# A change to a kernel

A Trainium2 kernel in raw Bass. Each change is traced through the code before it is run; then its result is given, and at the end why.

## The inputs

From the reference program:

~~~python
D_MODEL = 2048
BATCH = 1
SEQ = 1024
DEPTH = 1
CHUNK = 64
EPS = 1e-6
NEG_INF = -1e30
A_HEADS = 6
A_DK = 128
A_DV = 128
A_QF = A_HEADS * A_DK
A_WIDTH = A_HEADS * A_DV
B_HEADS = 5
B_DH = 128
B_WIDTH = B_HEADS * B_DH
B_PREV_CHUNKS = 8
B_BAND = B_PREV_CHUNKS + 1
REL_CLIP = 128
C_HEADS = 5
C_DK = 64
C_DV = 128
C_QK = C_HEADS * C_DK
C_WIDTH = C_HEADS * C_DV
ROPE_BASE = 10000.0
D_MIX = A_WIDTH + B_WIDTH + C_WIDTH
SPLIT_SIZES = (A_QF, A_QF, A_WIDTH, A_WIDTH,
               B_WIDTH, B_WIDTH, B_WIDTH, B_WIDTH,
               C_QK, C_QK, C_WIDTH, C_WIDTH)
D_IN = 2 * A_QF + 2 * A_WIDTH + 4 * B_WIDTH + 2 * C_QK + 2 * C_WIDTH
kernel_name = "hybrid_hgrn2_bandattn_retention"
_drawn_inputs = setup_inputs
def setup_inputs(seed: int = 0) -> dict:
    key = jax.random.key(seed)
    ks = jax.random.split(key, 8)
    x = jax.random.normal(ks[0], (BATCH, SEQ, D_MODEL), jnp.float32)
    w_in = jax.random.normal(ks[1], (DEPTH, D_MODEL, D_IN), jnp.float32) * D_MODEL ** -0.5
    norm_gain = 1.0 + 0.05 * jax.random.normal(ks[2], (DEPTH, D_MODEL), jnp.float32)
    lb_logits = 0.5 * jax.random.normal(ks[3], (DEPTH, A_QF), jnp.float32)
    hgrn_norm_gain = 1.0 + 0.05 * jax.random.normal(ks[4], (DEPTH, A_DV), jnp.float32)
    rel_bias = 0.1 * jax.random.normal(ks[5], (DEPTH, B_HEADS, 2 * REL_CLIP + 1), jnp.float32)
    w_out = jax.random.normal(ks[6], (DEPTH, D_MIX, D_MODEL), jnp.float32) * D_MIX ** -0.5
    final_gain = 1.0 + 0.05 * jax.random.normal(ks[7], (D_MODEL,), jnp.float32)
    return {"x": x, "w_in": w_in, "norm_gain": norm_gain, "lb_logits": lb_logits,
            "hgrn_norm_gain": hgrn_norm_gain, "rel_bias": rel_bias, "w_out": w_out,
            "final_gain": final_gain}
def setup_inputs(seed=0):
    import zlib
    import numpy as np
    out = dict(_drawn_inputs(seed))
    spreads = {}
    factors = {'hgrn_norm_gain': 3.414, 'rel_bias': 29.628}
    for name, (base, spread) in spreads.items():
        noise = np.random.default_rng([zlib.crc32(name.encode()), seed]).standard_normal(out[name].shape)
        drawn = base * np.exp(spread * noise) if base else spread * noise
        out[name] = __import__('jax').numpy.asarray(drawn.astype(out[name].dtype))
    for name, factor in factors.items():
        out[name] = (out[name] * factor).astype(out[name].dtype)
    return out
~~~

## The kernel

This version passes the check below. Parts that the changes do not touch are left out, as marked.

~~~python
from contextlib import ExitStack
import numpy as np
import concourse.bass as bass
from concourse import mybir
F32 = mybir.dt.float32
F32R = mybir.dt.float32r
I8 = mybir.dt.int8
ALU = mybir.AluOpType
ACT = mybir.ActivationFunctionType
AX_X = mybir.AxisListType.X
P = 128
D_MODEL, SEQ = 2048, 1024
KB = D_MODEL // P
GRAN = 4
NG = KB // GRAN
BLK = SEQ // P
HALF = 512
EPS = 1e-6
NEG_INF = -1e30
SAFE = 40.0
A_HEADS, A_DK = 6, 128
B_HEADS, B_DH, B_BAND = 5, 128, 5
C_HEADS, C_DK = 5, 64
REL = 2 * 128 + 1
BAND = B_BAND * P
A0, B0, C0 = 0, A_HEADS, A_HEADS + B_HEADS
UNITS = A_HEADS + B_HEADS + C_HEADS
TA, TB = 0, 4 * A_HEADS
TC = TB + 4 * B_HEADS
TO = TC + 3 * C_HEADS
TILES = TO + D_MODEL // P
LEVELS = [64, 32, 16, 8, 4, 2, 1]
NL = len(LEVELS)
WIDE = 2
A_M0, A_M1 = 6, 7
B_M0, B_M1 = 1 + BLK, 2 * BLK
C_M0, C_M1 = 4, 3
M0_B, M1_B = A_HEADS * A_M0, A_HEADS * A_M1
M0_C, M1_C = M0_B + B_HEADS * B_M0, M1_B + B_HEADS * B_M1
M0_O = M0_C + C_HEADS * C_M0
def shape_tables():
    t = np.arange(P)
    ident = np.eye(P, dtype=np.float32)
    level = np.zeros((P, NL - WIDE, P), np.float32)
# ... lines 45 to 50 left out
    half = C_DK // 2
# ... lines 52 to 57 left out
    cos = np.tile(np.cos(ang).astype(np.float32).T, (4, 1))
    sin = np.tile(np.sin(ang).astype(np.float32).T, (4, 1))
# ... lines 60 to 69 left out
def build(nc, xT, w, gain, lbl, hgain, relb, fgain, ident_d, level_d, start_d, swap_d, rot_d, dec_d, outT):
    y_dram = nc.dram_tensor("y_scratch", (UNITS, P, SEQ), F32, kind="Internal").ap()
    rel_dram = nc.dram_tensor("rel_scratch", (B_HEADS, BAND + P), F32, kind="Internal").ap()
    with ExitStack() as ctx:
        def sb(name, shape, dt=F32):
            return ctx.enter_context(nc.sbuf_tensor(name, shape, dt))
        def sem(name):
            return ctx.enter_context(nc.semaphore(name))
        mv_hi = sb("mv_hi", [P, KB, SEQ], F32R)
        mv_lo = sb("mv_lo", [P, KB, SEQ], F32R)
        w_raw = [sb(f"w_raw{q}", [P, GRAN, P]) for q in range(NG)]
        w_hi = [sb(f"w_hi{q}", [P, GRAN, P], F32R) for q in range(NG)]
        w_lo = [sb(f"w_lo{q}", [P, GRAN, P], F32R) for q in range(NG)]
        arena = sb("arena", [P, 16, SEQ])
        rstd = sb("rstd", [P, SEQ])
        ident = sb("ident", [P, P])
        ones = sb("ones", [P, P])
        level = sb("level", [P, NL - WIDE, P], I8)
        gain_sb = sb("gain_sb", [P, KB])
        fgain_sb = sb("fgain_sb", [P, KB])
        hgain_sb = sb("hgain_sb", [P, 1])
        lb_all = sb("lb_all", [P, 4, A_HEADS])
        lb_now = sb("lb_now", [P, 4, 1])
# ... lines 93 to 95 left out
        row_inv = sb("row_inv", [P, 2, 1])
        wait_pad = sb("wait_pad", [P, 1])
        eps_sb = sb("eps_sb", [P, 1])
        def arr(n):
            return arena[:, n, :]
        relrow = arena[0:B_HEADS, 7, 0:REL]
        level_f32 = arena[:, 8, 0:(NL - WIDE) * P].rearrange("p (l t) -> p l t", l=NL - WIDE)
        start_f32 = arena[:, 9, 0:HALF]
        def blocks(n):
            return arena[:, n, :].rearrange("p (c t) -> p c t", c=BLK)
        T1, T2, T3, GATE, VT, V, Y = range(7)
        Q, K, B, LV0, LV1, SC, ST, KDT, QE = range(7, 16)
        BQ, BK, BP0, BP1, BT0, BT1, BIAS = range(7, 14)
        CQK, CK, CQD, CSC, CST, CKT, CCOS, CSIN, CDEC = range(7, 16)
        LV = [LV0, LV1]
        bias = arena[:, BIAS, 0:BAND]
        BP, BT = [BP0, BP1], [BT0, BT1]
# ... lines 113 to 115 left out
        prj = [ctx.enter_context(nc.psum_tensor(f"prj{n}", [P, SEQ], F32)) for n in range(2)]
        mix = [ctx.enter_context(nc.psum_tensor(f"mix{n}", [P, SEQ], F32)) for n in range(2)]
        def mixb(n):
            return mix[n][:, :].rearrange("p (c t) -> p c t", c=BLK)
        const_in = sem("const_in")
# ... lines 121 to 128 left out
        filled = [sem("mix0_filled"), sem("mix1_filled")]
        drained = [sem("mix0_drained"), sem("mix1_drained")]
        h_hi = sem("h_hi")
        ones_ready = sem("ones_ready")
# ... lines 133 to 146 left out
        silu_done = sem("silu_done")
# ... lines 148 to 153 left out
        z_under = sem("z_under")
        z_sum = sem("z_sum")
        logf_ready = sem("logf_ready")
        b_ready = sem("b_ready")
        k_ready = sem("k_ready")
        lb_copied = sem("lb_copied")
        lv_diff = sem("lv_diff")
        lv_exp = sem("lv_exp")
        lv_ready = sem("lv_ready")
        qe_exp = sem("qe_exp")
        qe_ready = sem("qe_ready")
        kd_diff = sem("kd_diff")
        kd_exp = sem("kd_exp")
        kd_ready = sem("kd_ready")
        end_ready = sem("end_ready")
        state_ready = sem("state_ready")
        osq_ready = sem("osq_ready")
        orms_ready = sem("orms_ready")
        y_ready = sem("y_ready")
        y_stored = sem("y_stored")
        bias_in = sem("bias_in")
        bias_ready = sem("bias_ready")
        p_max = sem("p_max")
# ... lines 177 to 195 left out
        XS = [T1, T2, T3, GATE]
        SQ = [VT, V]
        YS = [T3, CCOS, CSIN, VT]
        @block.sync
        def _(sp):
            def load_x(d):
                if d >= 4:
                    sp.wait_ge(h_lo, d - 3)
                    sp.wait_ge(sq_ready, d - 3)
                sp.dma_start(arr(XS[d % 4]), xT[d]).then_inc(x_in[d % 4], 16)
            def load_w(g, first=False):
                for q in range(NG):
                    if not first:
                        sp.wait_ge(w_split, g * NG + (q + 1 - NG))
                    sp.dma_start(w_raw[q][:], w[g, :, q]).then_inc(w_in[q], 16)
            sp.dma_start(gain_sb[:], gain).then_inc(gain_in, 16)
            load_x(0)
            load_x(1)
            load_w(0, first=True)
            for d in range(2, 4):
                load_x(d)
            sp.dma_start(ident[:], ident_d).then_inc(const_in, 16)
            sp.dma_start(level_f32, level_d).then_inc(const_in, 16)
            sp.dma_start(start_f32, start_d).then_inc(const_in, 16)
            sp.dma_start(fgain_sb[:], fgain).then_inc(const_in, 16)
            sp.dma_start(hgain_sb[:], hgain).then_inc(const_in, 16)
            sp.dma_start(lb_all[:, 3, :], lbl).then_inc(const_in, 16)
            sp.dma_start(relrow, relb).then_inc(const_in, 16)
            for d in range(4, 8):
                load_x(d)
            load_w(1)
            for d in range(8, KB):
                load_x(d)
            with sp.Fori(2, TILES) as g:
                load_w(g)
            for half in range(2):
                cols = slice(half * HALF, half * HALF + HALF)
                for c in range(KB):
                    sp.wait_ge(out_ready, half * KB + c + 1)
                    sp.dma_start(outT[c][:, cols], arr(c)[:, cols]).then_inc(out_stored, 16)
            sp.wait_ge(out_stored, 2 * 16 * KB)
            sp.wait_ge(y_stored, 16 * UNITS)
        @block.gpsimd
        def _(pool):
            nc.gpsimd.memset(ones[:], 1.0).then_inc(ones_ready, 1)
            nc.gpsimd.memset(eps_sb[:], EPS).then_inc(ones_ready, 1)
            pool.wait_ge(ones_ready, 1)
            def split(g, first=False):
                for q in range(NG):
                    pool.wait_ge(w_in[q], 16 * g + 16)
                    if not first:
                        pool.wait_ge(w_used, g * NG + (q + 1 - NG))
                    nc.gpsimd.tensor_tensor(w_hi[q][:], w_raw[q][:],
                                            ones[:, None, :].to_broadcast([P, GRAN, P]),
                                            ALU.mult).then_inc(w_hi_done, 1)
                    pool.wait_ge(w_hi_done, g * NG + q + 1)
                    nc.gpsimd.tensor_tensor(w_lo[q][:], w_raw[q][:], w_hi[q][:].bitcast(F32),
                                            ALU.subtract).then_inc(w_split, 1)
            split(0, first=True)
            with pool.Fori(1, TILES) as g:
                split(g)
        @block.tensor
        def _(pe):
            def nothing():
                pass
            def project(g, pair, free, stages, before=None):
                if free is not None:
                    pe.wait_ge(tile_evicted, free)
# ... lines 264 to 300 left out
            def project_last(g, pair, free, between):
                pe.wait_ge(tile_evicted, free)
                for half in range(2):
# ... lines 304 to 315 left out
                    last.then_inc(half_done, 1)
            def fill(n, before):
                pe.wait_ge(drained[n], before)
            def transposes(n, src, wait, value, before):
                pe.wait_ge(const_in, 112)
                pe.wait_ge(wait, value)
                fill(n, before)
                for c in range(BLK):
                    last = nc.tensor.transpose(mixb(n)[:, c, :], blocks(src)[:, c, :], ident[:])
                last.then_inc(filled[n], 1)
            def a_vtr(u):
                return transposes(0, VT, tile_evicted, 4 * u + 3, A_M0 * u + 4)
            def a_diag(u):
                def stage():
                    pe.wait_ge(silu_done, 2 * u + 1)
                    pe.wait_ge(k_ready, u + 1)
                    fill(1, A_M1 * u)
                    for c in range(BLK):
                        last = nc.tensor.matmul(mixb(1)[:, c, :], blocks(K)[:, c, :],
                                                blocks(Q)[:, c, :], start=True, stop=True)
                    last.then_inc(filled[1], 1)
                return stage
            def a_level(u, n):
                def stage():
                    m = n % 2
                    pe.wait_ge(lv_ready, 2 * (NL * u + n + 1))
                    fill(m, (A_M0 * u + n // 2) if m == 0 else (A_M1 * u + 1 + n // 2))
                    size = LEVELS[n]
                    for c in range(BLK):
                        if n < WIDE:
                            for early in range(0, P, 2 * size):
                                late = early + size
                                last = nc.tensor.matmul(
                                    mixb(m)[early:early + size, c, late:late + size],
                                    blocks(LV[n % 2])[:, c, early:early + size],
                                    blocks(LV[n % 2])[:, c, late:late + size], start=True, stop=True)
                        else:
                            last = nc.tensor.matmul(mixb(m)[:, c, :], blocks(LV[n % 2])[:, c, :],
                                                    blocks(LV[n % 2])[:, c, :], start=True, stop=True)
                    last.then_inc(filled[m], 1)
                return stage
            def a_kdtr(u):
                def stage():
                    transposes(1, T3, kd_ready, u + 1, A_M1 * u + 4)
                    a_vtr(u)
                return stage
            def a_state(u):
                def stage():
                    pe.wait_ge(drained[1], A_M1 * u + 5)
                    pe.wait_ge(drained[0], A_M0 * u + 5)
                    for c in range(BLK - 1):
                        last = nc.tensor.matmul(mixb(1)[:, c, :], blocks(KDT)[:, c, :],
                                                blocks(V)[:, c, :], start=True, stop=True)
                    last.then_inc(filled[1], 1)
                return stage
            def a_out(u):
                def stage():
                    pe.wait_ge(drained[1], A_M1 * u + 6)
                    pe.wait_ge(qe_ready, u + 1)
                    fill(0, A_M0 * u + 5)
                    for c in range(BLK):
                        last = nc.tensor.matmul(mixb(0)[:, c, :], blocks(V)[:, c, :],
                                                blocks(SC)[:, c, :], start=True, stop=(c == 0))
                        if c > 0:
                            last = nc.tensor.matmul(mixb(0)[:, c, :], blocks(ST)[:, c, :],
                                                    blocks(QE)[:, c, :], start=False, stop=True)
                    last.then_inc(filled[0], 1)
                return stage
            def sum_squares(n, value, before):
                def stage():
                    pe.wait_ge(osq_ready, value)
                    fill(n, before)
                    for half in range(2):
                        cols = slice(half * HALF, half * HALF + HALF)
                        last = nc.tensor.matmul(mix[n][:, cols], ones[:], arr(T2)[:, cols],
                                                start=True, stop=True)
                    last.then_inc(filled[n], 1)
                return stage
            def a_ss(u):
                return sum_squares(1, u + 1, A_M1 * u + 6)
            def b_scores(i, p):
                pe.wait_ge(tile_evicted, TB + 4 * i + 2)
                fill(0, M0_B + B_M0 * i + 1 + p)
                nk = min(p + 1, B_BAND)
                first = p + 1 - nk
                for lo in range(0, nk * P, HALF):
                    hi = min(nk * P, lo + HALF)
                    last = nc.tensor.matmul(mix[0][:, lo:hi], blocks(BQ)[:, p, :],
                                            arr(BK)[:, first * P + lo:first * P + hi],
                                            start=True, stop=True)
                last.then_inc(filled[0], 1)
            def b_ptr(i, p):
                pe.wait_ge(p_ready, BLK * i + p + 1)
                fill(1, M1_B + B_M1 * i + 2 * p)
                nk = min(p + 1, B_BAND)
                for j in range(nk):
                    last = nc.tensor.transpose(mixb(1)[:, j, :], blocks(BP[p % 2])[:, j, :], ident[:])
                last.then_inc(filled[1], 1)
            def b_pv(i, p):
                fill(1, M1_B + B_M1 * i + 2 * p + 1)
                nk = min(p + 1, B_BAND)
                for j in range(nk):
                    last = nc.tensor.matmul(mixb(1)[:, 5, :], blocks(V)[:, p + 1 - nk + j, :],
                                            blocks(BT[p % 2])[:, j, :], start=(j == 0),
                                            stop=(j == nk - 1))
                last.then_inc(filled[1], 1)
            def b_visit(i, n):
                def stage():
                    if n >= 2:
                        b_pv(i, n - 2)
                    if n < BLK:
                        b_scores(i, n)
                    if 1 <= n <= BLK:
                        b_ptr(i, n - 1)
                return stage
            def b_vtr(i):
                return lambda: transposes(0, VT, tile_evicted, TB + 4 * i + 3, M0_B + B_M0 * i)
            def c_swap(i):
                def stage():
                    pe.wait_ge(tile_evicted, TC + 3 * i + 1)
                    if isinstance(i, int) and i == 0:
                        pe.wait_ge(ctab_in, 48)
                    fill(0, M0_C + C_M0 * i)
                    for half in range(2):
                        cols = slice(half * HALF, half * HALF + HALF)
                        last = nc.tensor.matmul(mix[0][:, cols], swap, arr(T1)[:, cols],
                                                start=True, stop=True)
                    last.then_inc(filled[0], 1)
                return stage
            def c_ktr(i):
                return lambda: transposes(1, CQK, c_rot, i + 1, M1_C + C_M1 * i)
            def c_vtr(i):
                return lambda: transposes(0, VT, tile_evicted, TC + 3 * i + 2, M0_C + C_M0 * i + 1)
            def c_scores(i):
                def stage():
                    pe.wait_ge(c_k, i + 1)
                    pe.wait_ge(c_rot, i + 1)
                    fill(1, M1_C + C_M1 * i + 1)
                    for c in range(BLK):
                        last = nc.tensor.matmul(mixb(1)[:, c, :], blocks(CK)[:, c, :],
                                                blocks(CQK)[:, c, :], start=True, stop=True)
                    last.then_inc(filled[1], 1)
                return stage
            def c_state(i):
                def stage():
                    pe.wait_ge(drained[1], M1_C + C_M1 * i + 1)
                    fill(0, M0_C + C_M0 * i + 2)
                    kt = arena[:, CKT, 0:BLK * C_DK].rearrange("p (c k) -> p c k", c=BLK)
                    for c in range(BLK - 1):
                        last = nc.tensor.matmul(mixb(0)[0:C_DK, c, :], kt[:, c, :],
                                                blocks(V)[:, c, :], start=True, stop=True)
                    last.then_inc(filled[0], 1)
                return stage
            def c_out(i):
                def stage():
                    pe.wait_ge(drained[0], M0_C + C_M0 * i + 3)
                    pe.wait_ge(c_qd, i + 1)
                    fill(1, M1_C + C_M1 * i + 2)
                    for c in range(BLK):
                        last = nc.tensor.matmul(mixb(1)[:, c, :], blocks(V)[:, c, :],
                                                blocks(CSC)[:, c, :], start=True, stop=(c == 0))
                        if c > 0:
                            last = nc.tensor.matmul(mixb(1)[:, c, :], blocks(CST)[:, c, :],
                                                    blocks(CQD)[:, c, :], start=False, stop=True)
                    last.then_inc(filled[1], 1)
                return stage
            def c_ss(i):
                return sum_squares(0, A_HEADS + i + 1, M0_C + C_M0 * i + 3)
            def a_late(u):
                return [a_level(u, 5), a_level(u, 6), a_kdtr(u), a_state(u),
                        nothing, a_out(u), a_ss(u), nothing]
            def b_late(i):
                return [b_visit(i, 4), b_visit(i, 5), b_visit(i, 6), b_visit(i, 7),
                        b_visit(i, 8), b_visit(i, 9), nothing, nothing]
            def c_late(i):
                return [c_out(i), c_ss(i), nothing, nothing, nothing, nothing, nothing, nothing]
            none8 = [nothing] * 8
            def ones_product(cols):
                return nc.tensor.matmul(mix[0][:, cols], ones[:], rstd[:, cols], start=True, stop=True)
            def start_tiles():
                def input_ss():
                    pe.wait_ge(ones_ready, 1)
                    pe.wait_ge(sq_added, KB)
                    for half in range(2):
                        last = ones_product(slice(half * HALF, half * HALF + HALF))
                    last.then_inc(ss_ready, 1)
                project_pair(0, (0, 1), lambda k: pe.wait_ge(h_lo, k + 1), before_last=input_ss)
                pe.wait_ge(rms_log, 1)
            def a_unit(u, late, start=False):
                g = 4 * u
                if start:
                    start_tiles()
                else:
                    project(g, 0, g - 1, late[0:4])
                    project(g + 1, 1, g, late[4:8])
                project(g + 2, 0, g + 1, [nothing, nothing, a_diag(u), a_level(u, 0)])
                project(g + 3, 1, g + 2, [a_level(u, 1), a_level(u, 2), a_level(u, 3), a_level(u, 4)])
            def b_unit(i, late):
                g = TB + 4 * i
                project(g, 0, g - 1, late[0:4])
                project(g + 1, 1, g, late[4:8])
                project(g + 2, 0, g + 1, none8[0:4])
                project(g + 3, 1, g + 2, [b_vtr_visit(i), b_visit(i, 1), b_visit(i, 2), b_visit(i, 3)])
            def b_vtr_visit(i):
                def stage():
                    b_vtr(i)()
                    b_visit(i, 0)()
                return stage
            def c_unit(i, late):
                g = TC + 3 * i
                project(g, 0, g, late[0:4])
                project(g + 1, 1, g, [nothing, c_swap(i), nothing, nothing])
                project(g + 2, 0, g + 1, [c_vtr_k(i), c_scores(i), c_state(i), nothing])
            def c_vtr_k(i):
                def stage():
                    c_ktr(i)()
                    c_vtr(i)()
                return stage
# ... lines 534 to 553 left out
            def output_ss(half):
                pe.wait_ge(sq_added, 2 * KB + half)
                ones_product(slice(half * HALF, half * HALF + HALF)).then_inc(ss_ready, 1)
            def first_output_ss():
                fill(0, M0_O)
                output_ss(0)
# ... lines 560 to 562 left out
        def _(act):
            def nothing():
                pass
            def exp(out, src, **kw):
                return nc.scalar.activation(out, src, ACT.Exp, **kw)
            def ln(out, src, **kw):
                return nc.scalar.activation(out, src, ACT.Ln, **kw)
            def inv_rms(src, dst, count, log_done):
                act.wait_ge(ones_ready, 2)
                ln(dst, src, scale=1.0 / count, bias=eps_sb[:, 0:1]).then_inc(*log_done[0:2])
                act.wait_ge(log_done[0], log_done[2])
                return exp(dst, dst, scale=-0.5)
            def sigmoid(m):
                act.wait_ge(silu_clamped, m + 1)
                exp(arr(T2), arr(T2), scale=-1.0).then_inc(silu_exp, 1)
                act.wait_ge(silu_exp, m + 1)
                ln(arr(T2), arr(T2), bias=1.0).then_inc(silu_log, 1)
                act.wait_ge(silu_log, m + 1)
                exp(arr(T2), arr(T2), scale=-1.0).then_inc(silu_sig, 1)
            def copy_v(fills):
                act.wait_ge(filled[0], fills)
                nc.scalar.activation(arr(V), mix[0][:], ACT.Copy).then_inc(drained[0], 1)
            def store_y(u):
                act.wait_ge(y_ready, u + 1)
                act.dma_start(y_dram[u], arr(Y)).then_inc(y_stored, 16)
# ... lines 588 to 600 left out
            act.wait_ge(ss_ready, 1)
            inv_rms(mix[0][:], rstd[:], D_MODEL, (rms_log, 1, 1)).then_inc(rstd_ready, 1)
            def a_unit(u):
                act.wait_ge(z_clamped, u + 1)
                exp(arr(T2), arr(T2), scale=-1.0).then_inc(z_exp, 1)
                act.wait_ge(z_exp, u + 1)
                ln(arr(T3), arr(T2), bias=1.0).then_inc(z_log, 1)
                act.wait_ge(lb_copied, u + 1)
                ln(arr(B), arr(T2), scale=lb_now[:, 0, :], bias=1.0).then_inc(z_loglb, 1)
                act.wait_ge(z_log, u + 1)
                exp(arr(K), arr(T3), scale=-1.0).then_inc(z_sig, 1)
                sigmoid(2 * u)
                act.wait_ge(b_ready, 2 * u + 2)
                exp(arr(QE), arr(B)).then_inc(qe_exp, 1)
                exp(end_dec[:, :], blocks(B)[:, :, P - 1]).then_inc(end_ready, 1)
                act.wait_ge(kd_diff, u + 1)
                exp(arr(T3), arr(T3)).then_inc(kd_exp, 1)
                for n in range(NL):
                    if n == NL - 1:
                        sigmoid(2 * u + 1)
                    act.wait_ge(lv_diff, 2 * (NL * u + n + 1))
                    exp(arr(LV[n % 2]), arr(LV[n % 2])).then_inc(lv_exp, 1)
                act.wait_ge(filled[1], A_M1 * u + 5)
                nc.scalar.activation(arr(KDT), mix[1][:], ACT.Copy).then_inc(drained[1], 1)
                copy_v(A_M0 * u + 5)
                norm(u, 2 * u + 2, 0, A_M0 * u + 6, 1, A_M1 * u + 7)
                store_y(u)
            def norm(m, gate, n_o, o_fills, n_ss, ss_fills):
                act.wait_ge(silu_done, gate)
                act.wait_ge(filled[n_o], o_fills)
                nc.scalar.activation(arr(T2), mix[n_o][:], ACT.Square).then_inc(osq_ready, 1)
                act.wait_ge(filled[n_ss], ss_fills)
                inv_rms(mix[n_ss][:], arr(T1), P, (drained[n_ss], 1, ss_fills)).then_inc(orms_ready, 1)
            with act.Fori(0, A_HEADS) as u:
                a_unit(u)
            def b_unit(i):
                act.wait_ge(drained[0], M0_B + B_M0 * i)
                act.dma_start(bias, bass.AP(tensor=rel_dram.tensor, offset=i * (BAND + P),
                                            ap=[[1, P], [1, BAND]])).then_inc(bias_in, 16)
# ... lines 640 to 669 left out
            def load_y(d):
                if d >= 4:
                    act.wait_ge(yl_lo, d - 3)
                act.dma_start(arr(YS[d % 4]), y_dram[d]).then_inc(yl_in[d % 4], 16)
            def y_hi(d, src):
                act.wait_ge(w_used, NG * (TO - 1) + d // GRAN + 1)
                nc.scalar.activation(mv_hi[:, d, :], src, ACT.Copy).then_inc(yl_hi, 1)
            def y_hi_loaded(d):
                act.wait_ge(yl_in[d % 4], 16 * (d // 4 + 1))
                y_hi(d, arr(YS[d % 4]))
            def first_y():
                act.wait_ge(y_stored, 16 * UNITS)
                for d in range(3):
                    load_y(d)
            def early_y():
                load_y(3)
                for d in range(8):
                    y_hi_loaded(d)
                    if d % 4 == 3:
                        for later in range(d + 1, d + 5):
                            load_y(later)
            def late_y():
                for d in range(8, KB - 1):
                    y_hi_loaded(d)
                    if d == 11:
                        for later in range(12, KB - 1):
                            load_y(later)
# ... lines 697 to 722 left out
        def _(dve):
# ... lines 724 to 726 left out
            def evict(g, pair, dst):
                dve.wait_ge(w_used, NG * g + NG)
                return tt(arr(dst), prj[pair][:], rstd[:], ALU.mult)
            def silu_evict(g, pair, m):
                evict(g, pair, T1).then_inc(tile_evicted, 1)
                dve.wait_ge(tile_evicted, g + 1)
                ts(arr(T2), arr(T1), -SAFE, None, ALU.max).then_inc(silu_clamped, 1)
            def silu_finish(m, dst, scale):
                dve.wait_ge(silu_sig, m + 1)
                stt(out=arr(dst), in0=arr(T1), scalar=scale, in1=arr(T2), op0=ALU.mult,
                    op1=ALU.mult).then_inc(silu_done, 1)
            def states(m, n, rows, st, fills, decay):
                dve.wait_ge(filled[n], fills)
                for c in range(BLK - 1):
                    cur = blocks(st)[0:rows, c + 1, :]
                    inc = mixb(n)[0:rows, c, :]
                    if c == 0:
                        new = nc.vector.tensor_copy(cur, inc)
                    else:
                        dve.wait_ge(state_ready, (BLK - 2) * m + c)
                        new = stt(out=cur, in0=blocks(st)[0:rows, c, :], scalar=decay(c), in1=inc,
                                  op0=ALU.mult, op1=ALU.add)
                    if c < BLK - 2:
                        new.then_inc(state_ready, 1)
                    else:
                        new.then_inc(drained[n], 1)
# ... lines 753 to 785 left out
            dve.wait_ge(w_used, 2 * NG)
            def lv_view(n, size):
                return arr(n).rearrange("p (a h t) -> p a h t", h=2, t=size)
            def lv_diff_of(u, n):
                size = LEVELS[n]
                if n >= 2:
                    m = n % 2
                    dve.wait_ge(filled[m], (A_M0 * u + n // 2) if m == 0 else (A_M1 * u + 1 + n // 2))
                b, lv = lv_view(B, size), lv_view(LV[n % 2], size)
                ref = b[:, :, 0, size - 1:size].to_broadcast([P, SEQ // (2 * size), size])
                tt(lv[:, :, 1, :], b[:, :, 1, :], ref, ALU.subtract).then_inc(lv_diff, 1)
                tt(lv[:, :, 0, :], ref, b[:, :, 0, :], ALU.subtract).then_inc(lv_diff, 1)
            def lv_mult(u, n):
                size = LEVELS[n]
                lv = lv_view(LV[n % 2], size)
                dve.wait_ge(lv_exp, NL * u + n + 1)
                tt(lv[:, :, 1, :], lv[:, :, 1, :], lv_view(Q, size)[:, :, 1, :], ALU.mult).then_inc(lv_ready, 1)
                tt(lv[:, :, 0, :], lv[:, :, 0, :], lv_view(K, size)[:, :, 0, :], ALU.mult).then_inc(lv_ready, 1)
            def lv_drain(u, n):
                m, size = n % 2, LEVELS[n]
                dve.wait_ge(filled[m], (A_M0 * u + 1 + n // 2) if m == 0 else (A_M1 * u + 2 + n // 2))
                dve.wait_ge(drained[1 - m], (A_M1 * u + 1 + n // 2) if m == 0 else (A_M0 * u + 1 + n // 2))
                if n < WIDE:
                    for early in range(0, P, 2 * size):
                        late = early + size
                        last = nc.vector.tensor_copy(blocks(SC)[early:early + size, :, late:late + size],
                                                     mixb(m)[early:early + size, :, late:late + size])
                    last.then_inc(drained[m], 1)
                    return
                nc.vector.memset(wait_pad[:], 0.0)
                nc.vector.copy_predicated(blocks(SC), level[:, n - WIDE:n - WIDE + 1, :].to_broadcast([P, BLK, P]),
                                          mixb(m)).then_inc(drained[m], 1)
            def a_unit(u):
                g = 4 * u
                nc.vector.tensor_copy(lb_now[:], lb_all[:, :, bass.ds(u, 1)]).then_inc(lb_copied, 1)
                evict(g, 0, T1).then_inc(tile_evicted, 1)
                dve.wait_ge(tile_evicted, g + 1)
                ts(arr(T2), arr(T1), -SAFE, None, ALU.max).then_inc(z_clamped, 1)
# ... lines 824 to 834 left out
                stt(out=arr(K), in0=arr(T2), scalar=lb_now[:, 1, :], in1=arr(K), op0=ALU.mult,
                    op1=ALU.mult).then_inc(k_ready, 1)
                dve.wait_ge(logf_ready, u + 1)
                for half in range(2):
                    cols = slice(half * HALF, half * HALF + HALF)
                    nc.vector.tensor_tensor_scan(arr(B)[:, cols], scan_mask[:], arr(T1)[:, cols], 0.0,
                                                 ALU.mult, ALU.add).then_inc(b_ready, 1)
                dve.wait_ge(b_ready, 2 * u + 2)
                dve.wait_ge(k_ready, u + 1)
                ends = blocks(B)[:, :, P - 1:P].to_broadcast([P, BLK, P])
                tt(blocks(T3), ends, blocks(B), ALU.subtract).then_inc(kd_diff, 1)
                silu_evict(g + 1, 1, 2 * u)
                lv_diff_of(u, 0)
                lv_diff_of(u, 1)
                silu_finish(2 * u, Q, A_DK ** -0.5)
                dve.wait_ge(silu_done, 2 * u + 1)
                dve.wait_ge(qe_exp, u + 1)
                tt(arr(QE), arr(QE), arr(Q), ALU.mult).then_inc(qe_ready, 1)
                dve.wait_ge(kd_exp, u + 1)
                tt(arr(T3), arr(T3), arr(K), ALU.mult).then_inc(kd_ready, 1)
                lv_mult(u, 0)
                dve.wait_ge(filled[1], A_M1 * u + 1)
                tt(blocks(SC), mixb(1), ident[:, None, :].to_broadcast([P, BLK, P]),
                   ALU.mult).then_inc(drained[1], 1)
                lv_mult(u, 1)
                evict(g + 2, 0, VT).then_inc(tile_evicted, 1)
                for n in range(NL):
                    if n + 2 < NL:
                        lv_diff_of(u, n + 2)
                    lv_drain(u, n)
                    if n == 3:
                        silu_evict(g + 3, 1, 2 * u + 1)
                    if n + 2 < NL:
                        lv_mult(u, n + 2)
                    if n == 4:
                        silu_finish(2 * u + 1, GATE, 1.0)
                dve.wait_ge(end_ready, u + 1)
                states(u, 1, P, ST, A_M1 * u + 6, lambda c: end_dec[:, c:c + 1])
                finish_y(u, u, 2 * u + 2, 0, A_M0 * u + 6, hgain_sb[:, 0:1])
            def finish_y(u, m, gate, n, o_drain, scale):
                dve.wait_ge(orms_ready, m + 1)
                dve.wait_ge(y_stored, 16 * u + 16)
                stt(out=arr(Y), in0=mix[n][:], scalar=scale, in1=arr(T1), op0=ALU.mult,
                    op1=ALU.mult).then_inc(drained[n], 1)
                dve.wait_ge(drained[n], o_drain)
                dve.wait_ge(silu_done, gate)
                tt(arr(Y), arr(Y), arr(GATE), ALU.mult).then_inc(y_ready, 1)
            with dve.Fori(0, A_HEADS) as u:
                a_unit(u)
            def b_block(i, p):
                nk = min(p + 1, B_BAND)
                w, m = nk * P, p % 2
                dve.wait_ge(filled[0], M0_B + B_M0 * i + 2 + p)
                if p >= 2:
                    dve.wait_ge(filled[1], M1_B + B_M1 * i + 2 * p - 3)
                stt(out=arr(BP[m])[:, 0:w], in0=mix[0][:, 0:w], scalar=B_DH ** -0.5,
                    in1=bias[:, 0:w][:, ::-1], op0=ALU.mult, op1=ALU.add).then_inc(drained[0], 1)
                dve.wait_ge(drained[0], M0_B + B_M0 * i + 2 + p)
                nc.vector.tensor_reduce(row_max[:, m, :], arr(BP[m])[:, 0:w], AX_X, ALU.max,
                                        negate=True).then_inc(p_max, 1)
# ... lines 895 to 899 left out
            def b_out(i, p):
                dve.wait_ge(filled[1], M1_B + B_M1 * i + 2 * p + 2)
                nc.vector.tensor_copy(blocks(Y)[:, p, :], mixb(1)[:, 5, :]).then_inc(drained[1], 1)
# ... lines 903 to 925 left out
            def y_lo(d, src):
                dve.wait_ge(yl_hi, d + 1)
                tt(mv_lo[:, d, :], src, mv_hi[:, d, :].bitcast(F32), ALU.subtract).then_inc(yl_lo, 1)
            def y_lo_loaded(first, end):
                for d in range(first, end):
                    dve.wait_ge(yl_in[d % 4], 16 * (d // 4 + 1))
                    y_lo(d, arr(YS[d % 4]))
# ... lines 933 to 975 left out
            def residual(c, pair, cols=slice(0, SEQ)):
                return tt(arr(c)[:, cols], prj[pair][:, cols], arr(c)[:, cols],
                          ALU.add).then_inc(tile_evicted, 1)
            def add_squares(c):
                dve.wait_ge(sq_ready, KB + c + 1)
                dve.wait_ge(sq_added, KB + c)
                tt(mix[1][:], mix[1][:], rstd[:], ALU.add).then_inc(sq_added, 1)
            def scale_half(half):
                cols = slice(half * HALF, half * HALF + HALF)
                dve.wait_ge(fin_rstd, half + 1)
                for c in range(KB):
                    stt(out=arr(c)[:, cols], in0=arr(c)[:, cols], scalar=fgain_sb[:, c:c + 1],
                        in1=rstd[:, cols], op0=ALU.mult, op1=ALU.mult).then_inc(out_ready, 1)
# ... lines 989 to 1016 left out
    at = np.concatenate([[0], np.cumsum(sizes)])
    aq, af, ai, ag, bq, bk, bv, bg, cq, ck, cv, cg = [int(n) for n in at[:-1]]
    cols = []
# ... lines 1020 to 1026 left out
    cols = np.concatenate(cols)
    def tiles(m):
        return m.reshape(NG, GRAN, P, -1, P).transpose(3, 2, 0, 1, 4)
# ... lines 1030 to 1039 left out
def kernel(**inputs):
# ... lines 1041 to 1045 left out
    args = [nc.dram_tensor(f"in_{name}", a.shape, mybir.dt.from_np(a.dtype), kind="ExternalInput").ap()
            for name, a in arrays.items()]
    out = nc.dram_tensor("outT", (KB, P, SEQ), F32, kind="ExternalOutput").ap()
# ... lines 1049 to 1053 left out
~~~

## The check

Each version is built for the chip and then run in the instruction-level simulator with its race detector on. The run must end, and the outputs must be finite and agree with the reference within bounds. A version can fail by a data race, a semaphore race, a deadlock, NaN or inf, wrong values, a read of memory that it has not written, or a refusal by the build. The simulator fills memory that was never written with NaN and refuses most reads of bytes that still belong to an earlier tile.

## Change 1, to the kernel above

~~~diff
--- before.py
+++ after.py
@@ -31,6 +31,7 @@
 TILES = TO + D_MODEL // P
 LEVELS = [64, 32, 16, 8, 4, 2, 1]
 NL = len(LEVELS)
+NM = NL - 1
 WIDE = 2
 A_M0, A_M1 = 6, 7
 B_M0, B_M1 = 1 + BLK, 2 * BLK
@@ -157,6 +158,9 @@
         b_ready = sem("b_ready")
         k_ready = sem("k_ready")
         lb_copied = sem("lb_copied")
+        near_diff = sem("near_diff")
+        near_exp = sem("near_exp")
+        near_prod = sem("near_prod")
         lv_diff = sem("lv_diff")
         lv_exp = sem("lv_exp")
         lv_ready = sem("lv_ready")
@@ -240,20 +244,20 @@
             nc.gpsimd.memset(ones[:], 1.0).then_inc(ones_ready, 1)
             nc.gpsimd.memset(eps_sb[:], EPS).then_inc(ones_ready, 1)
             pool.wait_ge(ones_ready, 1)
-            def split(g, first=False):
+            def split_w(g, first=False):
                 for q in range(NG):
                     pool.wait_ge(w_in[q], 16 * g + 16)
                     if not first:
                         pool.wait_ge(w_used, g * NG + (q + 1 - NG))
                     nc.gpsimd.tensor_tensor(w_hi[q][:], w_raw[q][:],
-                                            ones[:, None, :].to_broadcast([P, GRAN, P]),
+                                            ones[:][:, None, :].to_broadcast([P, GRAN, P]),
                                             ALU.mult).then_inc(w_hi_done, 1)
                     pool.wait_ge(w_hi_done, g * NG + q + 1)
                     nc.gpsimd.tensor_tensor(w_lo[q][:], w_raw[q][:], w_hi[q][:].bitcast(F32),
                                             ALU.subtract).then_inc(w_split, 1)
-            split(0, first=True)
+            split_w(0, first=True)
             with pool.Fori(1, TILES) as g:
-                split(g)
+                split_w(g)
         @block.tensor
         def _(pe):
             def nothing():
@@ -325,6 +329,11 @@
                 last.then_inc(filled[n], 1)
             def a_vtr(u):
                 return transposes(0, VT, tile_evicted, 4 * u + 3, A_M0 * u + 4)
+            def ones_products(out, src):
+                for at in range(0, src.shape[1], HALF):
+                    last = nc.tensor.matmul(out[:, at:at + HALF], ones[:], src[:, at:at + HALF],
+                                            start=True, stop=True)
+                return last
             def a_diag(u):
                 def stage():
                     pe.wait_ge(silu_done, 2 * u + 1)
@@ -335,10 +344,16 @@
                                                 blocks(Q)[:, c, :], start=True, stop=True)
                     last.then_inc(filled[1], 1)
                 return stage
+            def a_near(u):
+                def stage():
+                    pe.wait_ge(near_prod, 2 * u + 2)
+                    fill(0, A_M0 * u + 3)
+                    ones_products(mix[0], arr(LV0)[:, 0:HALF]).then_inc(filled[0], 1)
+                return stage
             def a_level(u, n):
                 def stage():
                     m = n % 2
-                    pe.wait_ge(lv_ready, 2 * (NL * u + n + 1))
+                    pe.wait_ge(lv_ready, 2 * (NM * u + n + 1))
                     fill(m, (A_M0 * u + n // 2) if m == 0 else (A_M1 * u + 1 + n // 2))
                     size = LEVELS[n]
                     for c in range(BLK):
@@ -385,11 +400,7 @@
                 def stage():
                     pe.wait_ge(osq_ready, value)
                     fill(n, before)
-                    for half in range(2):
-                        cols = slice(half * HALF, half * HALF + HALF)
-                        last = nc.tensor.matmul(mix[n][:, cols], ones[:], arr(T2)[:, cols],
-                                                start=True, stop=True)
-                    last.then_inc(filled[n], 1)
+                    ones_products(mix[n], arr(T2)).then_inc(filled[n], 1)
                 return stage
             def a_ss(u):
                 return sum_squares(1, u + 1, A_M1 * u + 6)
@@ -482,7 +493,7 @@
             def c_ss(i):
                 return sum_squares(0, A_HEADS + i + 1, M0_C + C_M0 * i + 3)
             def a_late(u):
-                return [a_level(u, 5), a_level(u, 6), a_kdtr(u), a_state(u),
+                return [a_level(u, 5), a_near(u), a_kdtr(u), a_state(u),
                         nothing, a_out(u), a_ss(u), nothing]
             def b_late(i):
                 return [b_visit(i, 4), b_visit(i, 5), b_visit(i, 6), b_visit(i, 7),
@@ -491,10 +502,11 @@
                 return [c_out(i), c_ss(i), nothing, nothing, nothing, nothing, nothing, nothing]
             none8 = [nothing] * 8
             def ones_product(cols):
-                return nc.tensor.matmul(mix[0][:, cols], ones[:], rstd[:, cols], start=True, stop=True)
+                return nc.tensor.matmul(mix[0][:, cols], ones[:], rstd[:, cols], start=True,
+                                        stop=True)
             def start_tiles():
                 def input_ss():
-                    pe.wait_ge(ones_ready, 1)
+                    pe.wait_ge(ones_ready, 2)
                     pe.wait_ge(sq_added, KB)
                     for half in range(2):
                         last = ones_product(slice(half * HALF, half * HALF + HALF))
@@ -615,11 +627,12 @@
                 exp(end_dec[:, :], blocks(B)[:, :, P - 1]).then_inc(end_ready, 1)
                 act.wait_ge(kd_diff, u + 1)
                 exp(arr(T3), arr(T3)).then_inc(kd_exp, 1)
-                for n in range(NL):
-                    if n == NL - 1:
-                        sigmoid(2 * u + 1)
-                    act.wait_ge(lv_diff, 2 * (NL * u + n + 1))
+                for n in range(NM):
+                    act.wait_ge(lv_diff, 2 * (NM * u + n + 1))
                     exp(arr(LV[n % 2]), arr(LV[n % 2])).then_inc(lv_exp, 1)
+                sigmoid(2 * u + 1)
+                act.wait_ge(near_diff, u + 1)
+                exp(arr(LV0)[:, 0:HALF], arr(LV0)[:, 0:HALF]).then_inc(near_exp, 1)
                 act.wait_ge(filled[1], A_M1 * u + 5)
                 nc.scalar.activation(arr(KDT), mix[1][:], ACT.Copy).then_inc(drained[1], 1)
                 copy_v(A_M0 * u + 5)
@@ -798,9 +811,27 @@
             def lv_mult(u, n):
                 size = LEVELS[n]
                 lv = lv_view(LV[n % 2], size)
-                dve.wait_ge(lv_exp, NL * u + n + 1)
+                dve.wait_ge(lv_exp, NM * u + n + 1)
                 tt(lv[:, :, 1, :], lv[:, :, 1, :], lv_view(Q, size)[:, :, 1, :], ALU.mult).then_inc(lv_ready, 1)
                 tt(lv[:, :, 0, :], lv[:, :, 0, :], lv_view(K, size)[:, :, 0, :], ALU.mult).then_inc(lv_ready, 1)
+            def near_diff_of(u):
+                dve.wait_ge(filled[0], A_M0 * u + 3)
+                b = lv_view(B, 1)
+                tt(arr(LV0)[:, 0:HALF], b[:, :, 1, 0], b[:, :, 0, 0], ALU.subtract).then_inc(near_diff, 1)
+            def near_mult(u):
+                dve.wait_ge(near_exp, u + 1)
+                near = arr(LV0)[:, 0:HALF]
+                tt(near, near, lv_view(Q, 1)[:, :, 1, 0], ALU.mult).then_inc(near_prod, 1)
+                dve.wait_ge(near_prod, 2 * u + 1)
+                tt(near, near, lv_view(K, 1)[:, :, 0, 0], ALU.mult).then_inc(near_prod, 1)
+            def near_drain(u):
+                dve.wait_ge(filled[0], A_M0 * u + 4)
+                dve.wait_ge(drained[1], A_M1 * u + 4)
+                nc.vector.memset(wait_pad[:], 0.0)
+                odd = blocks(SC).rearrange("p c (t two) -> p c t two", two=2)[:, :, :, 1]
+                mask = level[:, NM - WIDE:NM - WIDE + 1, 1::2].to_broadcast([P, BLK, P // 2])
+                nc.vector.copy_predicated(odd, mask, mix[0][:, 0:HALF].rearrange(
+                    "p (c t) -> p c t", c=BLK)).then_inc(drained[0], 1)
             def lv_drain(u, n):
                 m, size = n % 2, LEVELS[n]
                 dve.wait_ge(filled[m], (A_M0 * u + 1 + n // 2) if m == 0 else (A_M1 * u + 2 + n // 2))
@@ -858,16 +889,20 @@
                    ALU.mult).then_inc(drained[1], 1)
                 lv_mult(u, 1)
                 evict(g + 2, 0, VT).then_inc(tile_evicted, 1)
-                for n in range(NL):
-                    if n + 2 < NL:
+                for n in range(NM):
+                    if n + 2 < NM:
                         lv_diff_of(u, n + 2)
+                    if n == 4:
+                        near_diff_of(u)
                     lv_drain(u, n)
                     if n == 3:
                         silu_evict(g + 3, 1, 2 * u + 1)
-                    if n + 2 < NL:
+                    if n + 2 < NM:
                         lv_mult(u, n + 2)
                     if n == 4:
+                        near_mult(u)
                         silu_finish(2 * u + 1, GATE, 1.0)
+                near_drain(u)
                 dve.wait_ge(end_ready, u + 1)
                 states(u, 1, P, ST, A_M1 * u + 6, lambda c: end_dec[:, c:c + 1])
                 finish_y(u, u, 2 * u + 2, 0, A_M0 * u + 6, hgain_sb[:, 0:1])
~~~

### Trace

1. Hunks in order.
- `NM = NL - 1` = 6.
- New semaphores `near_diff`, `near_exp`, `near_prod`.
- GpSimd: `split` renamed `split_w`; `ones[:][:, None, :]` is the same view.
- PE: `ones_products` helper; `a_near` writes `mix[0][:, 0:512]` (first bank of `mix[0]`) from `LV0[:, 0:512]`; the `lv_ready` wait uses NM; `sum_squares` uses the helper; `a_level(u, 6)` becomes `a_near(u)`; `input_ss` waits `ones_ready` 2.
- ACT: level loop over n = 0..5, then `sigmoid(2u+1)`, then an exp on `LV0[:, 0:HALF]`.
- DVE: `lv_exp` wait uses NM; new `near_diff_of`, `near_mult`, `near_drain`; loop over NM with these inserted.

2. Level counters. Per head DVE runs `lv_diff_of` for 0, 1 before the loop and n+2 = 2..5 for n = 0..3: six calls, 12 increments of `lv_diff`. ACT waits `2 * (NM * u + n + 1)`: 2..12 at u=0, 38..48 at u=3, 62..72 at u=5. `lv_exp` gains 6 per head; `lv_mult` waits 1..6, then 31..36 at u=5. `lv_ready` gains 12 per head; PE waits 2..12, and 72 for `a_level(5, 5)`. All three totals (72, 36, 72) are reached exactly.

3. Near counters. `near_diff` +1 per head, ACT waits u+1. `near_exp` +1, DVE waits u+1. `near_prod` +2; DVE waits 2u+1, PE waits 2u+2: (1, 2), (7, 8) at u=3, (11, 12) at u=5. Can 2u+1 be met by either increment? The second `tt` stands behind `dve.wait_ge(near_prod, 2 * u + 1)`, so only the first can supply it. That wait also orders the in-place read-after-write; the Trainium skill, VectorE: DVE Perf Modes, warns that a same-engine read-after-write needs a semaphore.

4. Do `filled` and `drained` keep their totals? `filled[0]` per head: levels 0, 2, 4 give 6u+1..6u+3, `a_near` 6u+4, `a_vtr` 6u+5, `a_out` 6u+6, which matches `A_M0 = 6`. `drained[0]`: `lv_drain` 0, 2, 4, `near_drain` 6u+4, `copy_v` 6u+5, `finish_y` 6u+6. `mix[1]`: diag, levels 1, 3, 5, kd transposes, state, ss give seven. The removed block held these waits: `lv_diff_of(6)`: `filled[0]` ≥ 6u+3; `a_level(6)`: `fill(0, 6u+3)`; `lv_drain(6)`: `filled[0]` ≥ 6u+4 and `drained[1]` ≥ 7u+1+3. `near_diff_of`, `a_near` and `near_drain` carry those four values, each confirmed against the count above.

5. Buffer LV0. Who last touched it before `near_diff_of` writes columns 0..511? Level 4: DVE diff, ACT exp, DVE `lv_mult(u, 4)`, PE `a_level(u, 4)`. The PE matmuls wait `lv_ready` ≥ 2(6u+5), and the last increments `filled[0]` to 6u+3, which `near_diff_of` waits on. The chain continues `near_diff` → ACT exp → `near_exp` → two `tt` → `near_prod` → PE matmul. Next head: `lv_diff_of(u+1, 0)` overwrites LV0 without a wait of its own, but DVE has passed `dve.wait_ge(filled[0], A_M0 * u + 4)` in `near_drain`, signalled by the `a_near` matmul. Only the half just written is read.

6. Reads of B, Q, K. B was awaited by `b_ready` ≥ 2u+2, K by `k_ready`, Q by `silu_done` ≥ 2u+1, all earlier in DVE's `a_unit`. Their next writes come in head u+1, after `states` and `finish_y`; those wait on fills downstream of `a_near`, hence of both `near_prod` increments. Part of `a_unit` is in left-out lines.

7. PSUM. `a_near` waits `drained[0]` ≥ 6u+3, from `lv_drain(u, 4)`, so DVE's read of level 4 has completed. The output is 512 fp32 columns with `start=True`: one bank, the limit that the Trainium skill, PSUM — Partial Sum Buffer, gives for a matmul. `near_drain` reads it after 6u+4; `a_vtr` overwrites after `drained[0]` ≥ 6u+4. `ones` is written before `ones_ready`, which PE waits to 2 in `input_ss`; GpSimd posts exactly two increments. `sum_squares` on `arr(T2)`: `src.shape[1]` = 1024 gives at = 0, 512, the two matmuls of before.

8. Deadlock? DVE at n=4, u=0: `near_diff_of` needs `filled[0]` 3, from `a_level(0, 4)`, which needs `lv_mult(4)` (n=2) and `drained[0]` 2 (n=2). `lv_drain(4)` needs `drained[1]` 3 (n=3). `near_mult` needs ACT: exp of level 5 (diff issued at n=3), `sigmoid(1)` needing `silu_clamped` 2 (n=3, `silu_evict(g+3)`, whose projection holds levels 1..4 as before), then `near_diff` 1. n=5: `lv_drain(5)` needs `filled[1]` 4 from `a_level(0, 5)`, which needs `lv_mult(5)` (n=3) and `drained[1]` 3. PE then `a_near` needs `near_prod` 2 (n=4). Every wait points back in program order. ACT's order, exp 5, sigmoid, last exp, is unchanged. `project` is partly left out; the stage keeps its slot.

9. Values. With size 1, a = 512 pairs. The old level gave SC[s=2a', t=2a'+1] = Σ_d K[d,s]·exp(0) · Q[d,t]·exp(B[d,t]−B[d,s]). New: `near[d,a]` = exp(B[d,2a+1]−B[d,2a])·Q[d,2a+1]·K[d,2a]; the ones matmul sums over d and puts the sum in every partition. Column a = 64c + j: a=0 is tokens (0,1); a=200 is c=3, j=8, tokens 400, 401, block columns 16, 17; a=511 is c=7, j=63, column 127. `odd[p,c,j]` is SC column 2j+1. The mask is `level[:, 4:5, 1::2]`; NM−WIDE = 4 is the slice `lv_drain(6)` used and the last of 5. Its element j is column 2j+1. For the old full Gram matrix to be right, that mask had to select only (s even, t = s+1), since any other entry mixes wrong factors; so even columns lose nothing and partition 2j receives the pair sum. The table's fill lines are left out.

10. SC ordering and operands. `near_drain` waits `drained[1]` ≥ 7u+4, the completion of `lv_drain(5)`'s write to SC, and `lv_drain(5)` waited `drained[0]` 6u+3. Does `a_out` see it? `a_out` does `fill(0, 6u+5)`, from `copy_v`, after `a_vtr`, after `drained[0]` 6u+4. Shapes agree at [128, 8, 64]. One PSUM input; SC and mask are SBUF at partition 0; steps of 2 elements stay inside the row, and an int8 start at offset 1 is legal according to the Trainium skill, SBUF — State Buffer. The neighbour `memset(wait_pad)` replaces the one removed with `lv_drain(6)`, and waits on `drained[1]` separate it from the previous one. Whether the builder accepts a strided `copy_predicated` the Trainium skill does not say. No SBUF or PSUM is added; three semaphores are small growth.

11. Weighing. Counts match, every new access has a closing wait, and the arithmetic equals the old level. The riskiest new access is the overwrite of LV0 in `near_diff_of`, closed by `dve.wait_ge(filled[0], A_M0 * u + 3)`. The residual risk is a refusal of the strided views in `near_drain`. The version is expected to pass.

Verdict before the run: it passes the check (chance of passing: 82 in 100).

### Result

The version passed the check.

## Why change 1 passed

A near version read memory that it had not written, or went out of bounds:

~~~text
RuntimeError: Attempt to read data for sbuf tensor arena (id: 21) accessed memory that's potentially conflicting with
  - arena_split (line 84, 
~~~

From that version to this one (the hunks that bear on the fault; 9 others are left out):

~~~diff
--- before.py
+++ after.py
@@ -82,10 +82,8 @@
         w_hi = [sb(f"w_hi{q}", [P, GRAN, P], F32R) for q in range(NG)]
         w_lo = [sb(f"w_lo{q}", [P, GRAN, P], F32R) for q in range(NG)]
-        with nc.sbuf_tensor("arena_split", [P, 16, SEQ], F32R) as arena_split:
-            pass
         arena = sb("arena", [P, 16, SEQ])
         rstd = sb("rstd", [P, SEQ])
         ident = sb("ident", [P, P])
-        ones = sb("ones", [P, P], F32R)
+        ones = sb("ones", [P, P])
         level = sb("level", [P, NL - WIDE, P], I8)
         gain_sb = sb("gain_sb", [P, KB])
@@ -105,7 +103,4 @@
         level_f32 = arena[:, 8, 0:(NL - WIDE) * P].rearrange("p (l t) -> p l t", l=NL - WIDE)
         start_f32 = arena[:, 9, 0:HALF]
-        ones_f32 = arena[:, 9, HALF:HALF + P]
-        def split(n):
-            return arena_split[:, n, :]
         def blocks(n):
             return arena[:, n, :].rearrange("p (c t) -> p c t", c=BLK)
@@ -344,24 +330,24 @@
             def a_vtr(u):
                 return transposes(0, VT, tile_evicted, 4 * u + 3, A_M0 * u + 4)
-            def ones_products(out, hi, lo):
-                width = hi.shape[1]
-                for at in range(0, width, HALF):
-                    cols = slice(at, at + HALF)
-                    nc.tensor.matmul(out[:, cols], ones[:], hi[:, cols], start=True, stop=False)
-                    last = nc.tensor.matmul(out[:, cols], ones[:], lo[:, cols], start=False,
-                                            stop=True)
+            def ones_products(out, src):
+                for at in range(0, src.shape[1], HALF):
+                    last = nc.tensor.matmul(out[:, at:at + HALF], ones[:], src[:, at:at + HALF],
+                                            start=True, stop=True)
                 return last
             def a_diag(u):
                 def stage():
-                    pe.wait_ge(diag_lo, u + 1)
+                    pe.wait_ge(silu_done, 2 * u + 1)
+                    pe.wait_ge(k_ready, u + 1)
                     fill(1, A_M1 * u)
-                    ones_products(mix[1][:], split(ST), split(SC)).then_inc(filled[1], 1)
+                    for c in range(BLK):
+                        last = nc.tensor.matmul(mixb(1)[:, c, :], blocks(K)[:, c, :],
+                                                blocks(Q)[:, c, :], start=True, stop=True)
+                    last.then_inc(filled[1], 1)
                 return stage
             def a_near(u):
                 def stage():
-                    pe.wait_ge(near_lo, u + 1)
+                    pe.wait_ge(near_prod, 2 * u + 2)
                     fill(0, A_M0 * u + 3)
-                    ones_products(mix[0][:], split(LV0)[:, HALF:SEQ],
-                                  split(LV0)[:, 0:HALF]).then_inc(filled[0], 1)
+                    ones_products(mix[0], arr(LV0)[:, 0:HALF]).then_inc(filled[0], 1)
                 return stage
             def a_level(u, n):
@@ -642,6 +628,4 @@
                 act.wait_ge(kd_diff, u + 1)
                 exp(arr(T3), arr(T3)).then_inc(kd_exp, 1)
-                act.wait_ge(diag_prod, u + 1)
-                nc.scalar.activation(split(ST), arr(SC), ACT.Copy).then_inc(diag_hi, 1)
                 for n in range(NM):
                     act.wait_ge(lv_diff, 2 * (NM * u + n + 1))
@@ -650,7 +634,4 @@
                 act.wait_ge(near_diff, u + 1)
                 exp(arr(LV0)[:, 0:HALF], arr(LV0)[:, 0:HALF]).then_inc(near_exp, 1)
-                act.wait_ge(near_prod, 2 * u + 2)
-                nc.scalar.activation(split(LV0)[:, HALF:SEQ], arr(LV0)[:, 0:HALF],
-                                     ACT.Copy).then_inc(near_hi, 1)
                 act.wait_ge(filled[1], A_M1 * u + 5)
                 nc.scalar.activation(arr(KDT), mix[1][:], ACT.Copy).then_inc(drained[1], 1)
@@ -846,8 +825,4 @@
                 dve.wait_ge(near_prod, 2 * u + 1)
                 tt(near, near, lv_view(K, 1)[:, :, 0, 0], ALU.mult).then_inc(near_prod, 1)
-            def near_low(u):
-                dve.wait_ge(near_hi, u + 1)
-                tt(split(LV0)[:, 0:HALF], arr(LV0)[:, 0:HALF], arr(LV0)[:, HALF:SEQ],
-                   ALU.subtract).then_inc(near_lo, 1)
             def near_drain(u):
                 dve.wait_ge(filled[0], A_M0 * u + 4)
@@ -905,11 +880,8 @@
                 silu_finish(2 * u, Q, A_DK ** -0.5)
                 dve.wait_ge(silu_done, 2 * u + 1)
-                tt(arr(SC), arr(Q), arr(K), ALU.mult).then_inc(diag_prod, 1)
                 dve.wait_ge(qe_exp, u + 1)
                 tt(arr(QE), arr(QE), arr(Q), ALU.mult).then_inc(qe_ready, 1)
                 dve.wait_ge(kd_exp, u + 1)
                 tt(arr(T3), arr(T3), arr(K), ALU.mult).then_inc(kd_ready, 1)
-                dve.wait_ge(diag_hi, u + 1)
-                tt(split(SC), arr(SC), arr(ST), ALU.subtract).then_inc(diag_lo, 1)
                 lv_mult(u, 0)
                 dve.wait_ge(filled[1], A_M1 * u + 1)
~~~

The rule comes from the message and the stated check: most reads through one tensor name are refused when the bytes were last written through another name on the same space.

The exposed place is the near product in LV0. This version uses one name throughout. `near_diff_of`, the exp and `near_mult` write `arr(LV0)[:, 0:HALF]`, and `ones_products(mix[0], arr(LV0)[:, 0:HALF])` reads those 512 columns behind `pe.wait_ge(near_prod, 2 * u + 2)`. The first write is held off level 4's matmuls by `dve.wait_ge(filled[0], A_M0 * u + 3)`.

The near version opened and closed `arena_split` just before allocating `arena`. The message reports the two as conflicting, so they share bytes. `nc.scalar.activation(split(ST), arr(SC), ACT.Copy)` writes ST as `arena_split`, and `tt(split(SC), arr(SC), arr(ST), ALU.subtract)` then reads it as `arena`. The message names no instruction; this is likely the refused read, since among the printed lines it is the first such read in head 0. `near_low` repeats the pattern: `arr(LV0)[:, HALF:SEQ]` is read after being written as `split(LV0)[:, HALF:SEQ]`.

Both reads stand behind semaphores (`diag_hi`, `near_hi`), so the refusal concerns the name and not the ordering. The behaviour of either version on a chip is not run.

The trace in hindsight. Steps 4 and 5 decided it: the four waits on `filled` and `drained` (6u+3, 6u+3, 6u+4, 7u+4) carry over from level 6, and LV0 columns 0..511 are written before they are read. The totals in step 2 (72, 36, 72) recount correctly. Step 6 rested partly on left-out lines of `a_unit`, step 8 on `project`, and step 9 inferred the mask's content without the table's fill lines. The pass settles, for the build and the simulator, that the strided `copy_predicated` is accepted and that the mask selects the right entries. The same on a chip is not run.

To carry over. When a change replaces a pipeline stage in raw Bass, carry over, with its recounted value, each removed wait that still orders an access of the new stage, unless something else already orders that access. Where a second tensor is laid over the same SBUF bytes, check that every read uses the name through which those bytes were last written.
